# A change to a kernel

A Trainium2 kernel in Tile for eight cores. Each change is traced through the code before it is run; then its result is given, and at the end why.

## The inputs

From the reference program:

~~~python
D_MODEL = 1024
BATCH = 1
SEQ = 512
DEPTH = 2
CHUNK = 64
D_MIX = D_MODEL
GM_WIDTH = D_MIX // 2
GM_HEADS = 8
GM_HEAD_DIM = GM_WIDTH // GM_HEADS
GM_BLOCK = 128
SB_WIDTH = D_MIX - GM_WIDTH
SB_HEADS = 8
SB_HEAD_DIM = SB_WIDTH // SB_HEADS
SB_BLOCK = 128
IN_COLS = 2 * GM_WIDTH + 3 * SB_WIDTH
PEER_HEADS = 8
PEER_QUERY_DIM = 256
PEER_HALF = PEER_QUERY_DIM // 2
N_KEYS = 128
N_EXPERTS = N_KEYS * N_KEYS
PEER_TOPK = 16
PEER_BLOCK = 128
ADA_SCALE = 0.5
EPS = 1e-6
kernel_name = "hybrid_gmlp_stickbreaking_peer_adaln"
_drawn_inputs = setup_float32
def setup_float32(seed: int = 0) -> dict:
    key = jax.random.key(0)
    ks = jax.random.split(key, 20)
    f32 = jnp.float32
    nrm = lambda k, shape, s: jax.random.normal(k, shape, f32) * s
    L, D = DEPTH, D_MODEL
    return {
        "x": nrm(ks[0], (BATCH, SEQ, D), 1.0),
        "c": nrm(ks[1], (BATCH, D), 1.0),
        "ada_w": nrm(ks[2], (L, D, 6 * D), ADA_SCALE * D ** -0.5),
        "ada_b": nrm(ks[3], (L, 6 * D), 0.02),
        "norm_mix": 1.0 + nrm(ks[4], (L, D), 0.05),
        "norm_ffn": 1.0 + nrm(ks[5], (L, D), 0.05),
        "w_in": nrm(ks[6], (L, D, IN_COLS), D ** -0.5),
        "gm_ws": nrm(ks[7], (L, GM_HEADS, GM_BLOCK, GM_BLOCK), GM_BLOCK ** -0.5),
        "gm_bs": 1.0 + nrm(ks[8], (L, GM_HEADS, GM_BLOCK), 0.1),
        "gm_vnorm": 1.0 + nrm(ks[9], (L, GM_WIDTH), 0.05),
        "out_norm_a": 1.0 + nrm(ks[10], (L, GM_WIDTH), 0.05),
        "out_norm_b": 1.0 + nrm(ks[11], (L, SB_WIDTH), 0.05),
        "w_out": nrm(ks[12], (L, D_MIX, D), D_MIX ** -0.5),
        "peer_wq": nrm(ks[13], (L, D, PEER_HEADS * PEER_QUERY_DIM), D ** -0.5),
        "peer_k1": nrm(ks[14], (L, N_KEYS, PEER_HALF), PEER_HALF ** -0.5),
        "peer_k2": nrm(ks[15], (L, N_KEYS, PEER_HALF), PEER_HALF ** -0.5),
        "peer_u": nrm(ks[16], (L, N_EXPERTS, D), D ** -0.5),
        "peer_v": nrm(ks[17], (L, N_EXPERTS, D), PEER_HEADS ** -0.5),
        "final_norm": 1.0 + nrm(ks[18], (D,), 0.05),
    }
def setup_float32(seed=0):
    import zlib
    import numpy as np
    out = dict(_drawn_inputs(seed))
    spreads = {}
    factors = {'norm_ffn': 2.988, 'gm_vnorm': 4.664, 'out_norm_a': 3.31, 'out_norm_b': 3.27}
    for name, (base, spread) in spreads.items():
        noise = np.random.default_rng([zlib.crc32(name.encode()), seed]).standard_normal(out[name].shape)
        drawn = base * np.exp(spread * noise) if base else spread * noise
        out[name] = __import__('jax').numpy.asarray(drawn.astype(out[name].dtype))
    for name, factor in factors.items():
        out[name] = (out[name] * factor).astype(out[name].dtype)
    return out
def setup_inputs():
    return {k: jnp.asarray(v).astype(jnp.bfloat16) for k, v in setup_float32(0).items()}
~~~

## The kernel

This version passes the check below. Parts that the changes do not touch are left out, as marked.

~~~python
import heapq
import itertools
import concourse.bass as bass
from concourse import mybir
f32, bf, i32, u16 = mybir.dt.float32, mybir.dt.bfloat16, mybir.dt.int32, mybir.dt.uint16
AF = mybir.ActivationFunctionType
ALU = mybir.AluOpType
AX = mybir.AxisListType
W8 = ("core_a", "core_b", "hbm")
EPS = 1e-6
GROUPS = [list(range(8))]
L, D, NT = 2, 1024, 4
SKEW = 4.0
UX = 10
D0, D1, D2 = 3, 2, 1
PU0 = 15
PU1 = 15
HW = ("op", {"G": 1.11})
NACT, NEF, NEM, NGR = 3, 3, 2, 2
AHEAD = 3
RAW = 1
VWAIT = 11
NUN = 4
ADAEFF = 1.2
WARM = 65
UFIRST = True
D3 = 3
VW = 4
CP = ((0, 10, 20, 30), (40, 50, 60, 70))
VP = ((0, 10, 20, 30), (40, 50, 60, 70))
UP = ((0, 10, 20, 30), (40, 50, 60, 70))
def input_shard_spec():
    return {
        "gm_ws": (None, W8, None, None),
        "gm_bs": (None, W8, None),
        "gm_vnorm": (None, W8),
        "peer_wq": (None, None, W8),
        "peer_u": (None, W8, None),
        "peer_v": (None, W8, None),
    }
class Plan:
    LAT = 0.16
    def __init__(self, res):
        self.now, self.seq = 0.0, itertools.count()
        self.time, self.free_at, self.ready = [], {}, []
        self.res, self.blocked, self.events, self.waiters = dict(res), {}, set(), {}
    def spawn(self, gen, prio, at=None, pending=None):
        heapq.heappush(self.time, (self.now if at is None else at, next(self.seq), gen, prio, pending))
    def set(self, ev):
        self.events.add(ev)
        for gen, prio in self.waiters.pop(ev, []):
            self.spawn(gen, prio)
    def step(self, gen, prio, pending):
        while True:
            try:
                cmd, arg = pending or next(gen)
            except StopIteration:
                return
            pending = None
            if cmd == "op":
                self.ready.append((prio, next(self.seq), arg, gen))
                return
            if cmd == "wait":
                self.spawn(gen, prio, self.now + arg)
                return
            if cmd == "prio":
                prio = arg
            elif cmd == "get":
                if self.res[arg] > 0:
                    self.res[arg] -= 1
                else:
                    heapq.heappush(self.blocked.setdefault(arg, []), (prio, next(self.seq), gen))
                    return
            elif cmd == "put":
                if self.blocked.get(arg):
                    p, _, g = heapq.heappop(self.blocked[arg])
                    self.spawn(g, p)
                else:
                    self.res[arg] += 1
            elif cmd == "ev" and arg not in self.events:
                self.waiters.setdefault(arg, []).append((gen, prio))
                return
    def run(self):
        while self.time or self.ready:
            granted = True
            while granted:
                granted = False
                self.ready.sort(key=lambda r: r[:2])
                for n, (prio, _, opts, gen) in enumerate(self.ready):
                    free = [(c, e) for e, c in opts.items() if self.free_at.get(e, 0.0) <= self.now + 1e-9]
                    if free:
                        cost, eng = min(free, key=lambda f: (f[1] != "A", f))
                        del self.ready[n]
                        self.free_at[eng] = self.now + cost
                        heapq.heappush(self.time, (self.now + cost, next(self.seq), None, prio, None))
                        self.grant(gen, prio, eng, cost)
                        granted = True
                        break
            if not self.time:
                assert not self.ready
                break
            t, _, gen, prio, pending = heapq.heappop(self.time)
            self.now = max(self.now, t)
            if gen is not None:
                self.step(gen, prio, pending)
        assert not self.waiters and not any(self.blocked.values()), (self.waiters, self.blocked)
    def grant(self, gen, prio, eng, cost):
        try:
            nxt = gen.send(eng)
        except StopIteration:
            return
        self.spawn(gen, prio, self.now + cost + self.LAT, nxt)
def V(c):
    return "op", {"V": c}
def A(c):
    return "op", {"A": c}
def P(c):
    return "op", {"P": c}
def G(c):
    return "op", {"G": c}
def X(v, a):
    return "op", {"V": v, "A": a}
def VG(v, g):
    return "op", {"V": v, "G": g}
def GET(t):
    return "get", t
def PUT(t):
    return "put", t
def WAIT(d):
    return "wait", d
def EV(e):
    return "ev", e
def kernel(tc, ins, outs):
# ... lines 134 to 136 left out
    pid = sync.partition_id()
    plan = Plan({"pm": 4, "pu": 2, "pv": 2, "un": NUN, "ef": NEF, "em": NEM, "act": NACT, "gr": NGR, "DMA": 1,
                 "en": 1, "stick": 1, "mix": 2, "topk": 1, "gs": 1, "norm": 3, "pb": 2, "om": 1, "prm": 2})
    def cprio(l, j):
        return CP[l][j]
    with tc.sbuf_pool(name="const", bufs=1) as cp, \
# ... lines 143 to 145 left out
        def psum(shape, dt, tag, name):
            return pp.tile(shape, dt, tag=tag, bufs={"pu": 2, "pv": 2, "pm": 4}[tag], name=name)
        def pm(shape, dt=f32, name="pm"):
            return psum(shape, dt, "pm", name)
        warm = cp.tile([128, 1], f32, name="warm")
        vec.memset(warm[:], 0.0)
        act.activation(warm[:], warm[:], AF.Gelu_apprx_tanh)
        vrow = cp.tile([128, 128], bf, name="vrow")
# ... lines 154 to 156 left out
        def late_vectors():
            sync.dma_start(out=vrow2[0:16, :], in_=ins["norm_ffn"].rearrange("l (k p) -> (l k) p", p=128))
            sync.dma_start(out=vrow2[16:18, 0:64], in_=ins["out_norm_a"].rearrange("l (r c) -> r l c", c=64)[bass.ds(pid, 1), :, :])
            sync.dma_start(out=vrow2[16:18, 64:128], in_=ins["out_norm_b"].rearrange("l (r c) -> r l c", c=64)[bass.ds(pid, 1), :, :])
            sync.dma_start(out=vrow2[18:20, :], in_=ins["gm_bs"].rearrange("l h p -> (l h) p"))
            sync.dma_start(out=vrow2[20:28, :], in_=ins["final_norm"].rearrange("(k p) -> k p", p=128))
        vrow2 = cp.tile([64, 128], bf, name="vrow2")
        vec.memset(vrow2[:], 0.0)
        xin = wk.tile([128, 1024], bf, tag="un", bufs=NUN, name="xin")[0:64, 0:D]
        xsrc = ins["x"][0].rearrange("(j c i) d -> c j i d", j=4, c=8)
        def load_x():
            sync.dma_start(out=xin, in_=xsrc[bass.ds(pid, 1), :, :, :])
            sync.dma_start(out=vrow[8:20, :], in_=ins["ada_b"].rearrange("l (i r p) -> r (l i) p", r=8, p=128)[bass.ds(pid, 1), :, :])
        onesf = cp.tile([128, 128], f32, name="onesf")
        vec.memset(onesf[:], 1.0)
        identf = cp.tile([128, 128], f32, name="identf")
        pool_e.affine_select(out=identf[:], in_=onesf[:], pattern=[[-1, 128]], compare_op=ALU.is_equal,
                             fill=0.0, base=0, channel_multiplier=1)
        ident = cp.tile([128, 128], bf, name="ident")
        vec.tensor_copy(ident[:], identf[:])
        ones = cp.tile([128, 128], bf, name="ones")
        vec.memset(ones[:], 1.0)
        iota = cp.tile([128, 128], bf, name="iota")
        pool_e.iota(iota[:], pattern=[[1, 128]], base=0, channel_multiplier=0, allow_small_or_imprecise_dtypes=True)
        iota4 = cp.tile([128, 128, 4], bf, name="iota4")
        vec.tensor_copy(iota4[:], iota[:].unsqueeze(2).to_broadcast([128, 128, 4]))
        zer = cp.tile([128, 128], f32, name="zer")
        vec.memset(zer[:], 0.0)
        masknf = wk.tile([128, 128], f32, tag="h1", bufs=3, name="masknf")
        pool_e.affine_select(out=masknf[:], in_=zer[:], pattern=[[-1, 128]], compare_op=ALU.is_gt,
                             fill=-1e30, base=0, channel_multiplier=1)
        mhalf = cp.tile([128, 2], f32, name="mhalf")
        vec.memset(mhalf[:], -0.5)
        maskn = cp.tile([128, 128], bf, name="maskn")
        vec.tensor_copy(maskn[:], masknf[:])
        self32 = cp.tile([128, 16], f32, name="self32")
        vec.tensor_reduce(out=self32[:], in_=identf[:].rearrange("p (r i) -> p i r", i=16), axis=AX.X, op=ALU.add)
        sel = cp.tile([128, 16], bf, name="sel")
        vec.tensor_copy(sel[:], self32[:])
        issued = []
        def load(parts, depth, eff=1.0):
            yield GET("DMA")
            for nbytes, emit in parts:
                ins_ = emit()
                if ins_ is not None:
                    issued.append(ins_.ins)
                    if len(issued) > depth:
                        tc.add_manual_dep(issued[-1], issued[-1 - depth].name,
                                          mybir.DependencyInfo(mybir.DependencyClass.Sync, mybir.DependencyReason.DATA),
                                          reason="short DMA queues")
                dt = nbytes / 330e3 * eff
                yield WAIT(max(dt + 0.05, (dt + 2.0) / depth))
            yield PUT("DMA")
        adaw, w_in, w_out, wq, kT, wsT, vg = ({} for _ in range(7))
        uT, vt = {}, {}
        def load_ada(l, depth, parts):
            src = ins["ada_w"][l].rearrange("(k p) (i r c) -> r i p k c", p=128, i=6, r=8)
            for t in parts:
                a = wp.tile([128, 2, 8, 128], bf, tag=f"vt{4 * l + t}", bufs=1, name=f"adaw{l}_{t}")
                adaw[l, t] = a
                yield from load([(128 * 2048, lambda z=z: sync.dma_start(
                    out=a[:, z, :, :], in_=src[bass.ds(pid, 1), 2 * t + z, :, :, :])) for z in range(2)], depth, ADAEFF)
            if parts[0] == 0:
                plan.spawn(modulation(l, 0, 2), (0 if l == 0 else 500), plan.now + 2.0)
            if parts[-1] == 2:
                plan.spawn(modulation(l, 2, 6), (5 if l == 0 else 500), plan.now + 2.0)
        def load_in(l, depth):
            w = wp.tile([128, 8, 320], bf, tag="w_in", bufs=1, name=f"w_in{l}")
            src = ins["w_in"][l].rearrange("(k p) (g h c) -> g p k h c", p=128, g=5, h=8)
            for slot, g in enumerate((0, 1, 4, 2, 3)):
                if l == 0 and slot == 2:
                    yield EV(("sent", 0, 0))
                    yield WAIT(0.3)
                yield from load([(128 * 8 * 128, lambda: sync.dma_start(
                    out=w[:, :, slot * 64:slot * 64 + 64], in_=src[g, :, :, bass.ds(pid, 1), :]))], depth, 1.8)
            w_in[l] = w
            def small():
                vg[l] = wp.tile([128, 64], bf, tag="vg", bufs=2, name=f"vg{l}")
                sync.dma_start(out=vg[l][:], in_=ins["gm_vnorm"][l:l + 1, :].to_broadcast([128, 64]))
                wsr = wk.tile([128, 128], bf, tag="wsr", bufs=2, name=f"wsr{l}")
                sync.dma_start(out=wsr[:], in_=ins["gm_ws"][l, 0])
                plan.spawn(ws_transpose(l, wsr), 20, plan.now + 2.5)
            yield from load([(128 * 3 * 128, small)], depth)
        def ws_transpose(l, wsr):
            yield GET("pm")
            yield P(0.07)
            p = pm([128, 128], bf, "wsp")
            pe.transpose(p[:], wsr[:], ident[:])
            yield V(0.2)
            t = wp.tile([128, 128], bf, tag="wsT", bufs=2, name=f"wsT{l}")
            vec.tensor_copy(t[:], p[:])
            vec.memset(t[64:128, 0:64], 0.0)
            wsT[l] = t
            yield PUT("pm")
            plan.set(("mixw", l))
        def load_out(l, depth):
            wo = wp.tile([128, 1024], bf, tag="w_out", bufs=1, name=f"w_out{l}")
            so = ins["w_out"][l].rearrange("(ab r c) d -> ab r c d", ab=2, c=64)
            def emit():
                sync.dma_start(out=wo[0:64, :], in_=so[0, bass.ds(pid, 1), :, :])
                return sync.dma_start(out=wo[64:128, :], in_=so[1, bass.ds(pid, 1), :, :])
            yield from load([(128 * 2048, emit)], depth)
            w_out[l] = wo
            yield WAIT(2.0)
            plan.set(("w_out", l))
        def load_keys(l, depth):
            wq[l] = wp.tile([128, 8, 256], bf, tag="wq", bufs=1, name=f"wq{l}")
            src = ins["peer_wq"][l].rearrange("(k p) c -> p k c", p=128)
            yield from load([(128 * 2048, lambda z=z: sync.dma_start(out=wq[l][:, 4 * z:4 * z + 4, :], in_=src[:, 4 * z:4 * z + 4, :]))
                             for z in range(2)], depth)
            kr = []
            def emit2():
                for h, nm in enumerate(("peer_k1", "peer_k2")):
                    kr.append(wk.tile([128, 128], bf, tag="wsr", bufs=2, name=f"kr{l}{h}"))
                    sync.dma_start(out=kr[h][:], in_=ins[nm][l])
            yield from load([(128 * 512, emit2)], depth)
            plan.spawn(key_transpose(l, kr), 20, plan.now + 2.0)
        def key_transpose(l, kr):
            yield GET("pm")
            yield P(0.15)
            p = pm([128, 2, 128], bf, "wsp")
            for h in range(2):
                pe.transpose(p[:, h, :], kr[h][:], ident[:])
            yield X(0.25, 0.27)
            kT[l] = wp.tile([128, 2, 128], bf, tag="kT", bufs=2, name=f"kT{l}")
            vec.tensor_copy(kT[l][:], p[:])
            yield PUT("pm")
            plan.set(("keyw", l))
        def load_u(l, prio, depth, part):
            src = ins["peer_u"][l].rearrange("(e p) d -> p e d", p=128)
            for e in part:
                yield GET("un")
                un = wk.tile([128, 1024], bf, tag="un", bufs=NUN, name=f"un{l}_{e}")
                yield from load([(128 * 2048, lambda: sync.dma_start(out=un[:], in_=src[:, e, :]))], depth)
                plan.spawn(u_transpose(l, e, un, prio), prio, plan.now + 2.0)
        def u_transpose(l, e, un, prio):
            if l > 0 and e >= UX:
                yield EV(("u_free", l - 1, e))
            yield GET("pu")
            p = None
            for kk in range(2):
                yield P(0.27)
                if p is None:
                    p = psum([128, 8, 128], bf, "pu", "up")
                for k in range(4 * kk, 4 * kk + 4):
                    pe.transpose(p[:, k, :], un[:, 128 * k:128 * k + 128], ident[:])
            yield PUT("un")
            eng = yield X(0.6, 0.9)
            t = wp.tile([128, 8, 128], bf, tag=f"uT{e + 16 * (l > 0 and e < UX)}", bufs=1, name=f"uT{l}_{e}")
            (vec.tensor_copy if eng == "V" else act.copy)(t[:], p[:])
            uT[l, e] = t
            yield PUT("pu")
            plan.set(("uT", l, e))
        def load_v(l, depth, part=range(8)):
            src = ins["peer_v"][l].rearrange("(e p) d -> p e d", p=128)
            for e2 in part:
                if l > 0:
                    yield EV(("v_free", l - 1, e2))
                else:
                    yield EV(("ada", 0 if e2 < 4 else 1))
                t = wp.tile([128, 2, 1024], bf, tag=f"vt{e2}", bufs=1, name=f"vt{l}_{e2}")
                vt[l, e2] = t
                yield from load([(128 * 2048, lambda z=z: sync.dma_start(out=t[:, z, :], in_=src[:, 2 * e2 + z, :]))
                                 for z in range(2)], depth)
                plan.spawn(later(2.0, ("vt", l, e2)), 0)
        uses = {}
        def used(ev, n=NT):
            uses[ev] = uses.get(ev, 0) + 1
            if uses[ev] == n:
                plan.set(ev)
        def later(d, ev):
            yield WAIT(d)
            plan.set(ev)
        queued, triggers = [], []
        def behind(ins_, other):
            tc.add_manual_dep(ins_, other.name, mybir.DependencyInfo(mybir.DependencyClass.NoSync, mybir.DependencyReason.DATA),
                              reason="Pool's order")
        def in_order(bi):
            if queued:
                behind(bi.ins, queued[-1])
            queued.append(bi.ins)
        def exchange(dst, src, stream, **pat):
            with tc.collective(replica_groups=GROUPS, shared_outs=[dst], sems=1, stream=stream) as cc:
                (recv,) = cc.sems
                inc = cc.remote_dma_broadcast_einops(dst, src, remote_sem=recv, **pat)
                if len(triggers) >= AHEAD:
                    for signal in cc.barrier_signals[:1]:
                        behind(signal, triggers[-AHEAD])
                in_order(cc.triggers[-1])
                triggers.append(cc.triggers[-1].ins)
                cc.wait_inc(recv, inc, acquire=[dst])
        vcol = cp.tile([128, 64], f32, name="vcol")
        cact = cp.tile([128, 8], bf, name="cact")
        xt = [cp.tile([128, 8, 16], f32, name=f"x{j}") for j in range(NT)]
        mods = {}
        def vectors():
            yield WAIT(4.2)
            yield GET("pm")
            yield P(0.07)
            pvv = pm([128, 64], bf, "pvv")
            pe.transpose(pvv[:], vrow[0:64, :], ident[0:64, 0:64])
# ... lines 358 to 361 left out
            th = cp.tile([128, 8], f32, name="silu_t")
            act.activation(th[:], vcol[:, 0:8], AF.Tanh, scale=0.5)
            yield V(0.08)
            sil = cp.tile([128, 8], f32, name="sil")
            vec.scalar_tensor_tensor(sil[:], th[:], 1.0, vcol[:, 0:8], ALU.add, ALU.mult)
            yield V(0.08)
            vec.tensor_scalar(cact[:], sil[:], 0.5, None, ALU.mult)
            yield WAIT(0.0)
            plan.set("vec")
        def vectors2():
            yield WAIT(2.0)
            yield GET("pm")
            yield P(0.07)
            pvv = pm([128, 64], bf, "pvv")
            pe.transpose(pvv[:], vrow2[:], ident[0:64, 0:64])
            yield V(0.2)
            vec.tensor_copy(vcol[:, 36:64], pvv[:, 0:28])
            yield PUT("pm")
            plan.set("vec2")
        def tokens():
            yield WAIT(3.2)
            yield GET("pm")
            yield P(0.3)
# ... lines 385 to 387 left out
            for j in range(NT):
                yield V(0.2)
                vec.tensor_copy(xt[j][:], p[:, :, 16 * j:16 * j + 16])
                yield WAIT(0.0)
                plan.set(("x", j))
            yield PUT("pm")
        def modulation(l, i0, i1):
            yield EV("vec")
            n = i1 - i0
            yield GET("pm")
            yield P(8 * n * 0.03)
            p = pm([128, 8], f32, "pmod")
            for i in range(i0, i1):
                for k in range(8):
                    pe.matmul(p[:, i - i0:i - i0 + 1], lhsT=adaw[l, i // 2][:, i % 2, k, :],
                              rhs=cact[:, k:k + 1], start=(k == 0), stop=(k == 7))
            yield V(0.1)
            m = wk.tile([128, 4], f32, tag="msend", bufs=2, name=f"msend{l}_{i0}")
            vec.tensor_add(m[:, 0:n], p[:, 0:n], vcol[:, 8 + 6 * l + i0:8 + 6 * l + i1])
            yield PUT("pm")
            if i1 == 6:
                plan.set(("ada", l))
            me = cp.tile([128, 8, n], f32, name=f"mod{l}_{i0}")
            exchange(me[:], m[:, 0:n], "mod", repeat="R p f -> S p R f")
            plan.set(("sent", l, i0))
            yield WAIT(3.0 if l == 0 else 10.0)
            if i0 == 0:
                yield V(0.2)
                a1 = cp.tile([128, 8], f32, name=f"a1_{l}")
                vec.scalar_tensor_tensor(a1[:], me[:, :, 1], 1.0, vcol[:, 20 + 8 * l:28 + 8 * l], ALU.add, ALU.mult)
                mods[l] = dict(b1=me[:, :, 0], a1=a1[:])
                yield WAIT(0.0)
                plan.set(("mod", l))
            else:
                yield EV("vec2")
                yield EV(("mod", l))
                yield V(0.1)
                a2 = cp.tile([128, 8], f32, name=f"a2_{l}")
                vec.scalar_tensor_tensor(a2[:], me[:, :, 2], 1.0, vcol[:, 36 + 8 * l:44 + 8 * l], ALU.add, ALU.mult)
                mods[l].update(g1=me[:, :, 0], b2=me[:, :, 1], a2=a2[:], g2=me[:, :, 3])
                yield WAIT(0.0)
                plan.set(("mod2", l))
        def bc_k(ap, n):
            return ap.unsqueeze(1).to_broadcast([ap.shape[0], n, ap.shape[1]])
        def bc_in(ap, n):
            return ap.unsqueeze(2).to_broadcast([ap.shape[0], ap.shape[1], n])
        def rsqrt(ss, n, shape, nm, tag):
            yield V(0.08)
            x1 = wk.tile(shape, f32, tag="rs_x" + tag, bufs=3, name=f"rsx_{nm}")
            vec.tensor_scalar(x1[:], ss, 1.0 / n, EPS, ALU.mult, ALU.add)
            yield G(0.34 + 0.165 * shape[1])
            y = wk.tile(shape, f32, tag="rs_y" + tag, bufs=3, name=f"rsy_{nm}")
            in_order(pool_e.tensor_tensor(y[:], x1[:], mhalf[0:shape[0], 0:shape[1]], ALU.pow))
            return y[:]
        def spread(r, m, nm):
            yield G(0.3 * m)
            dg = wk.tile([16, m, 16], f32, tag=f"dg{m}", bufs=3, name=f"dg_{nm}")
            for i in range(m):
                in_order(pool_e.tensor_scalar(dg[:, i, :], identf[0:16, 0:16], r[:, i:i + 1], None, ALU.mult))
            yield GET("pm")
            yield P(0.12)
            p = pm([128, m, 16], f32, "prow")
            pe.matmul(p[:], lhsT=onesf[0:16, :], rhs=dg[:], start=True, stop=True)
            return p
        def rstd(src, n, nm):
            yield GET("norm")
            yield A(0.2)
            sq = wk.tile([128, 8, 16], bf, tag="xsq", bufs=3, name=f"xsq_{nm}")
# ... lines 456 to 464 left out
        def norm_h(l, j, a, b, tag):
            nm = f"{tag}{l}_{j}"
            h = wk.tile([128, 8, 16], bf, tag="h", bufs=3, name=f"h_{nm}")
            if a is not None:
                xa = wk.tile([128, 8, 16], f32, tag="h1", bufs=3, name=f"h1_{nm}")
# ... lines 470 to 478 left out
            else:
                h2 = wk.tile([128, 8, 16], f32, tag="h2", bufs=3, name=f"h2_{nm}")
# ... lines 481 to 487 left out
        def put_pm():
            yield PUT("pm")
        def scale_x(j, xa, a, done):
            yield V(0.2)
            vec.tensor_mul(xa[:], xt[j][:], bc_in(a, 16))
            yield WAIT(0.0)
            plan.set(done)
        def norm_ag(l, j, a, b, tag):
            nm = f"{tag}{l}_{j}"
            h = yield from norm_h(l, j, a, b, tag)
            yield GET("e" + tag)
            e = wk.tile([128, 8, 8, 16], bf, tag="e" + tag, bufs={"m": NEM, "f": NEF}[tag], name=f"e_{nm}")
            exchange(e[:], h[:], "ag" + tag + str(j % 2), repeat="R p k i -> S p R k i")
            yield WAIT(2.7)
            yield PUT("norm")
            return e
        def resid(j, p, g, nm, k0=0, k1=8):
            yield V(0.07 + 0.058 * (k1 - k0))
            t = wk.tile([128, 8, 16], f32, tag="res2", bufs=2, name=f"res_{nm}")
            vec.tensor_mul(t[:, k0:k1, :], p, bc_in(g[:, k0:k1], 16))
            vec.tensor_add(xt[j][:, k0:k1, :], xt[j][:, k0:k1, :], t[:, k0:k1, :])
        kT_s, sv_s = {}, {}
        def stick(l, j, hk, y, done):
            nm = f"{l}_{j}"
            if l not in kT_s:
                kT_s[l] = wk.tile([64, 512], bf, tag="kTs", bufs=2, name=f"kTs{l}")
# ... lines 514 to 521 left out
            qT = wk.tile([64, 128], bf, tag="qT", bufs=2, name=f"qT{nm}")
# ... lines 523 to 538 left out
            tht = wk.tile([128, 512], f32, tag="tht", bufs=1, name=f"tht{nm}")
# ... lines 540 to 542 left out
            keep = wk.tile([128, 512], f32, tag="keep", bufs=1, name=f"keep{nm}")
            if eng == "V":
                vec.tensor_scalar(keep[:, 0:Wd], tht[:, 0:Wd], -0.5, 0.5, ALU.mult, ALU.add)
            else:
                act.activation(keep[:, 0:Wd], tht[:, 0:Wd], AF.Copy, bias=0.5, scale=-0.5)
            cum = wk.tile([128, 516], f32, tag="cum", bufs=1, name=f"cum{nm}")
# ... lines 549 to 553 left out
            aw = wk.tile([128, 512], bf, tag="aw", bufs=2, name=f"aw{nm}")
# ... lines 555 to 561 left out
            aT = wk.tile([128, 512], bf, tag="aT", bufs=2, name=f"aT{nm}")
# ... lines 563 to 572 left out
            eng = yield X(0.13, 0.1)
            (vec.tensor_copy if eng == "V" else act.copy)(y[:, 64:128], pyb[:])
            yield PUT("pm")
            plan.set(done)
        def put_en(ev):
            yield EV(ev)
            yield PUT("en")
        def modulate(en, e, k, m, done):
            eng = yield X(0.26, 0.39)
            dst, src = en[:, k, :].rearrange("p (r i) -> p r i", i=16), e[:, :, k, :]
            if eng == "V":
                vec.tensor_scalar(dst, src, m["a1"][:, k:k + 1], m["b1"][:, k:k + 1], ALU.mult, ALU.add)
            else:
                act.activation(dst, src, AF.Identity, scale=m["a1"][:, k:k + 1], bias=m["b1"][:, k:k + 1])
            yield WAIT(0.0)
            plan.set(done)
        def half_ss(y, ss, ab, done):
            yield A(0.24)
            junk = wk.tile([128, 64], bf, tag="junk2", bufs=3, name="junk_y")
            act.activation(junk[:], y[:, 64 * ab:64 * ab + 64], AF.Square,
                           accum_out=ss[:, ab:ab + 1])
            plan.set(done)
        def mixer(l, j):
# ... lines 596 to 598 left out
            if raw:
                e = yield from norm_ag(l, j, None, None, "m")
                yield EV(("mod", l))
            else:
                yield EV(("mod", l))
                e = yield from norm_ag(l, j, mods[l]["a1"], mods[l]["b1"], "m")
# ... lines 605 to 607 left out
            y = wk.tile([128, 128], bf, tag="y", bufs=2, name=f"y{nm}")
            ss = wk.tile([128, 2], f32, tag="ss", bufs=2, name=f"ss{nm}")
# ... lines 610 to 613 left out
            en = wk.tile([128, 8, 128], bf, tag="en", bufs=1, name=f"en{nm}")
            if raw:
# ... lines 616 to 619 left out
                plan.spawn(stick(l, j, lambda k: en[:, k, :], y, ("stick", l, j)), n)
            else:
                eng = yield X(0.34, 0.95)
                (vec.tensor_copy if eng == "V" else act.copy)(
                    en[:].rearrange("p k (r i) -> p k r i", i=16), e[:].rearrange("p r k i -> p k r i"))
            yield GET("pm")
            yield P(0.8)
            puv = pm([128, 192], f32, "puv")
            for k in range(8):
                pe.matmul(puv[:], lhsT=en[:, k, :], rhs=w[:, k, 0:192], start=(k == 0), stop=(k == 7))
            used(("w_in_free", l), 2 * NT)
            if raw:
                plan.spawn(put_en(("k", l, j)), 0)
            else:
                yield PUT("en")
            yield A(0.16)
            guv = wk.tile([128, 128], f32, tag="guv", bufs=2, name=f"guv{nm}")
            act.activation(guv[:], puv[:, 0:128], AF.Gelu_apprx_tanh)
            yield V(0.13)
            sv = wk.tile([128, 64], bf, tag="sv", bufs=8, name=f"sv{nm}")
            vec.tensor_scalar(sv[:], puv[:, 128:192], 0.5, None, ALU.mult)
            sv_s[l, j] = sv
            yield PUT("pm")
            plan.set(("sv", l, j))
            yield A(0.24)
            junk = wk.tile([128, 64], f32, tag="junk", bufs=2, name=f"junk{nm}")
            ssv = wk.tile([128, 1], f32, tag="ssv", bufs=2, name=f"ssv{nm}")
            act.activation(junk[:], guv[:, 64:128], AF.Square, accum_out=ssv[:])
            rv = yield from rsqrt(ssv[:], 64, [128, 1], "v" + nm, "v")
            yield V(0.2)
            vh = wk.tile([128, 64], bf, tag="vh", bufs=2, name=f"vh{nm}")
            vec.scalar_tensor_tensor(vh[:], guv[:, 64:128], rv, vg[l][:], ALU.mult, ALU.mult)
            yield GET("pm")
            yield P(0.04)
            pz = pm([128, 64], f32, "pz")
            pe.matmul(pz[:], lhsT=wsT[l][:], rhs=vh[:], start=True, stop=True)
            yield V(0.2)
            vec.scalar_tensor_tensor(y[:, 0:64], pz[:], vcol[:, 54 + l:55 + l], guv[:, 0:64], ALU.add, ALU.mult)
            yield PUT("pm")
            plan.spawn(half_ss(y, ss, 0, ("ssa", l, j)), n)
            yield EV(("stick", l, j))
            plan.spawn(half_ss(y, ss, 1, ("ssb", l, j)), n)
            yield PUT("em")
            yield EV(("ssb", l, j))
            yield EV(("ssa", l, j))
            ssr = wk.tile([128, 8, 2], f32, tag="ssr", bufs=2, name=f"ssr{nm}")
            exchange(ssr[:], ss[:], "ss" + str(j % 2), repeat="R p f -> S p R f")
            yield WAIT(2.2)
            yield V(0.1)
            sst = wk.tile([128, 2], f32, tag="sst", bufs=2, name=f"sst{nm}")
            vec.tensor_reduce(out=sst[:], in_=ssr[:].rearrange("p r f -> p f r"), axis=AX.X, op=ALU.add)
            ry = yield from rsqrt(sst[:], 512, [128, 2], "y" + nm, "y")
            yield V(0.3)
            yn = wk.tile([128, 128], bf, tag="yn", bufs=2, name=f"yn{nm}")
            for ab in range(2):
                vec.tensor_scalar(yn[:, 64 * ab:64 * ab + 64], y[:, 64 * ab:64 * ab + 64], ry[:, ab:ab + 1], None, ALU.mult)
            yield GET("pm")
            yield P(0.07)
            py = pm([128, 128], bf, "py")
            pe.transpose(py[:], yn[:], ident[:])
            yield A(0.26)
            yT = wk.tile([128, 128], bf, tag="yT", bufs=2, name=f"yT{nm}")
            act.mul(yT[:], py[:], vcol[:, 52 + l:53 + l])
            yield PUT("pm")
            yield EV(("w_out", l))
            yield GET("om")
            om = wk.tile([128, 1024], bf, tag="om", bufs=1, name=f"om{nm}")
            for h in range(2):
                plan.spawn(out_part(l, yT, om, h, ("om", l, j, h)), n)
            for h in range(2):
                yield EV(("om", l, j, h))
            yield PUT("mix")
            yield GET("prm")
            prm = wk.tile([128, 1024], bf, tag="prm", bufs=2, name=f"prm{nm}")
            exchange(prm[:], om[:], "y" + str(j % 2), rearrange="R (S i) f -> S (R i) f")
            yield WAIT(2.9)
            yield PUT("om")
            yield GET("pm")
# ... lines 698 to 705 left out
        def out_part(l, yT, om, h, done):
            yield GET("pm")
            yield P(0.27)
            p = pm([128, 512], f32, "pop")
            pe.matmul(p[:], lhsT=yT[:], rhs=w_out[l][:, 512 * h:512 * h + 512], start=True, stop=True)
            used(("w_out_free", l), 2 * NT)
            eng = yield X(0.6, 0.48)
            (vec.tensor_copy if eng == "V" else act.copy)(om[:, 512 * h:512 * h + 512], p[:])
            yield PUT("pm")
            plan.set(done)
        def gate(l, j, e):
# ... lines 717 to 728 left out
            qs = wk.tile([128, 2, 128], bf, tag="qs", bufs=2, name=f"qs{nm}")
# ... lines 730 to 739 left out
            s = wk.tile([128, 2, 128], f32, tag="s", bufs=2, name=f"s{nm}")
            act.copy(s[:], psc[:])
            yield PUT("pm")
            vv = wk.tile([128, 2, 16], f32, tag="vv", bufs=2, name=f"vv{nm}")
            ii = wk.tile([128, 2, 16], u16, tag="ii", bufs=2, name=f"ii{nm}")
            s2 = wk.tile([128, 2, 128], f32, tag="s2", bufs=1, name=f"s2{nm}")
            yield V(0.42)
            for h in range(2):
                vec.max(vv[:, h, 0:8], s[:, h, :])
            yield V(0.82)
            for h in range(2):
# ... lines 751 to 754 left out
            for h in range(2):
                vec.max(vv[:, h, 8:16], s2[:, h, :])
            yield V(0.42)
            for h in range(2):
                vec.max_index(ii[:, h, 8:16], vv[:, h, 8:16], s2[:, h, :])
            yield V(0.42)
            cand = wk.tile([128, 16, 16], f32, tag="cand", bufs=1, name=f"cand{nm}")
            vec.tensor_add(cand[:], bc_in(vv[:, 0, :], 16), bc_k(vv[:, 1, :], 16))
            iib = wk.tile([128, 2, 16], bf, tag="iib", bufs=2, name=f"iib{nm}")
            vec.tensor_copy(iib[:], ii[:])
            cflat = cand[:].rearrange("p a b -> p (a b)")
            tv = wk.tile([128, 16], f32, tag="tv", bufs=2, name=f"tv{nm}")
            tp = wk.tile([128, 16], u16, tag="tp", bufs=2, name=f"tp{nm}")
            c2 = wk.tile([128, 256], f32, tag="c2", bufs=1, name=f"c2{nm}")
            yield V(0.34)
            vec.max(tv[:, 0:8], cflat)
            yield V(0.68)
            vec.match_replace(c2[:], tv[:, 0:8], cflat, -3.0e38)
            vec.max_index(tp[:, 0:8], tv[:, 0:8], cflat)
            yield V(0.34)
            vec.max(tv[:, 8:16], c2[:])
            yield V(0.48)
            vec.max_index(tp[:, 8:16], tv[:, 8:16], c2[:])
            dd = wk.tile([128, 16], f32, tag="dd", bufs=2, name=f"dd{nm}")
            vec.tensor_scalar(dd[:], tv[:], tv[:, 0:1], None, ALU.subtract)
            trip = wk.tile([128, 3, 16], bf, tag="trip", bufs=2, name=f"trip{nm}")
            plan.spawn(softmax(l, j, dd, trip), cprio(l, j), plan.now + 0.6)
            yield V(0.15)
            ab = wk.tile([128, 2, 16], u16, tag="ab", bufs=2, name=f"ab{nm}")
# ... lines 784 to 786 left out
            abf = wk.tile([128, 2, 16], bf, tag="abf", bufs=2, name=f"abf{nm}")
            vec.tensor_copy(abf[:], ab[:])
            eq = wk.tile([128, 2, 16, 16], bf, tag="eq", bufs=1, name=f"eq{nm}")
            pr = wk.tile([128, 2, 16, 16], bf, tag="pr", bufs=1, name=f"pr{nm}")
# ... lines 791 to 806 left out
            ts = wk.tile([16, 3, 128], bf, tag="ts", bufs=2, name=f"ts{nm}")
            act.copy(ts[:], pt[:])
            prr = wk.tile([128, 3, 16], bf, tag="prr", bufs=2, name=f"prr{nm}")
            exchange(prr[:], ts[:].rearrange("k q (s i) -> k q s i", i=16), "x" + str(j % 2), rearrange="R k q S i -> S (R k) q i")
            yield PUT("pm")
            yield WAIT(1.9)
            yield PUT("topk")
            yield GET("gs")
            gs = wk.tile([128, 8, 16, 16], bf, tag="gs", bufs=1, name=f"gs{nm}")
            done = []
            for q in range(4):
                oa = wk.tile([128, 128, 4], bf, tag="oa", bufs=2, name=f"oa{nm}{q}")
                ob = wk.tile([128, 128, 4], bf, tag="ob", bufs=2, name=f"ob{nm}{q}")
                tok = slice(4 * q, 4 * q + 4)
                yield V(0.335)
                vec.tensor_tensor(oa[:], iota4[:], bc_k(prr[:, 0, tok], 128), ALU.is_equal)
                plan.spawn(hot_weigh(oa, prr[:, 2, tok], ("oa", l, j, q)), cprio(l, j), plan.now + 0.4)
                yield V(0.335)
                vec.tensor_tensor(ob[:], iota4[:], bc_k(prr[:, 1, tok], 128), ALU.is_equal)
                plan.spawn(gate_rows(l, j, oa, ob, gs, q, ("g", l, j, q)), cprio(l, j), plan.now + 0.5)
            for q in range(4):
                yield EV(("g", l, j, q))
            yield GET("gr")
            gr = wk.tile([128, 8, 16, 16], bf, tag="gr", bufs=NGR, name=f"gr{nm}")
            exchange(gr[:], gs[:], "g" + str(j % 2), rearrange="R p S e i -> S p R e i")
            yield WAIT(3.2)
            yield PUT("gs")
            return gr
        def softmax(l, j, dd, trip):
            nm = f"{l}_{j}"
            yield A(0.11)
            tt = wk.tile([128, 16], f32, tag="tt", bufs=2, name=f"tt{nm}")
            act.activation(tt[:], dd[:], AF.Tanh, scale=0.5)
            yield V(0.08)
            den = wk.tile([128, 16], f32, tag="den", bufs=2, name=f"den{nm}")
            vec.tensor_scalar(den[:], tt[:], -1.0, 1.0, ALU.mult, ALU.add)
            yield V(0.17)
            rden = wk.tile([128, 16], f32, tag="rden", bufs=2, name=f"rden{nm}")
            vec.reciprocal(rden[:], den[:])
            yield V(0.09)
            ex = wk.tile([128, 16], f32, tag="ex", bufs=2, name=f"ex{nm}")
            se = wk.tile([128, 1], f32, tag="se", bufs=2, name=f"se{nm}")
            vec.scalar_tensor_tensor(ex[:], tt[:], 1.0, rden[:], ALU.add, ALU.mult, accum_out=se[:])
            yield V(0.08)
            rs = wk.tile([128, 1], f32, tag="rs", bufs=2, name=f"rs{nm}")
            vec.reciprocal(rs[:], se[:])
            yield V(0.14)
            vec.tensor_scalar(trip[:, 2, :], ex[:], rs[:], None, ALU.mult)
            yield WAIT(0.0)
            plan.set(("smax", l, j))
        def hot_weigh(oa, g, done):
            eng = yield HW
            if eng == "V":
                vec.tensor_mul(oa[:], oa[:], bc_k(g, 128))
            else:
                in_order(pool_e.tensor_mul(oa[:], oa[:], bc_k(g, 128)))
            yield WAIT(0.0)
            plan.set(done)
        def gate_rows(l, j, oa, ob, gs, q, done):
            yield EV(("oa", l, j, q))
            yield GET("pm")
            yield P(0.28)
            pg = pm([128, 4, 128], f32, "pg")
            for z in range(4):
                pe.matmul(pg[:, z, :], lhsT=ob[:, :, z], rhs=oa[:, :, z], start=True, stop=True)
            eng = yield X(0.6, 0.48)
            dst = gs[:, :, :, 4 * q:4 * q + 4].rearrange("p s e z -> p z (s e)")
            (vec.tensor_copy if eng == "V" else act.copy)(dst, pg[:])
            yield PUT("pm")
            plan.set(done)
        ats = {}
        def experts_in(l, j, e):
            yield GET("act")
            at = wk.tile([128, 16, 128], bf, tag="act", bufs=NACT, name=f"act{l}_{j}")
# ... lines 881 to 900 left out
        def experts_out(l, j, gr):
# ... lines 902 to 908 left out
            pb = wk.tile([128, 1024], bf, tag="pb", bufs=2, name=f"pb{nm}")
# ... lines 910 to 912 left out
            pr = wk.tile([128, 1024], bf, tag="prs", bufs=2, name=f"prs{nm}")
# ... lines 914 to 924 left out
            exchange(pr[:], pb[:], "p" + str(j % 2), rearrange="R (S i) f -> S (R i) f")
            yield WAIT(2.7)
            yield GET("pm")
            yield P(0.24)
# ... lines 929 to 934 left out
        def add_half(l, j, h, pb, pr):
# ... lines 936 to 938 left out
            exchange(pr[:, 512 * h:512 * h + 512], pb[:, 512 * h:512 * h + 512], "p" + str(h), rearrange="R (S i) f -> S (R i) f")
            yield WAIT(2.5)
            yield GET("pm")
            yield P(0.12)
# ... lines 943 to 948 left out
        def weigh(l, j, at, gr):
            for q in range(4):
                yield V(0.34)
                sl = at[:, 4 * q:4 * q + 4, :].rearrange("p e (r i) -> p e r i", i=16)
                vec.tensor_mul(sl, sl, gr[:, :, 4 * q:4 * q + 4, :].rearrange("p r e i -> p e r i"))
                yield WAIT(0.0)
                plan.set(("wa", l, j, q))
            yield PUT("gr")
        def half(l, j, h, at, pb):
            for q in range(4):
                yield EV(("wa", l, j, q))
            for e2 in range(VW):
                yield EV(("vt", l, e2))
            last = l == L - 1 and j == NT - 1
            if last and h:
# ... lines 964 to 966 left out
            for q in range(4):
                yield EV(("wa", l, j, q))
                for e2 in (2 * q, 2 * q + 1):
                    yield EV(("vt", l, e2))
                    yield P(0.53)
                    if p is None:
                        p = psum([128, 512], f32, "pv", "pv")
                    for e in (2 * e2, 2 * e2 + 1):
                        pe.matmul(p[:], lhsT=at[:, e, :], rhs=vt[l, e2][:, e % 2, 512 * h:512 * h + 512],
                                  start=(e == 0), stop=(e == 15))
                    if h == 1:
                        used(("v_free", l, e2))
            if last:
                plan.set(("pv", h))
            eng = yield X(0.6, 0.48)
            (vec.tensor_copy if eng == "V" else act.copy)(pb[:, 512 * h:512 * h + 512], p[:])
            yield PUT("pv")
            plan.set(("pb", l, j, h))
        od = out[0].rearrange("(j r i) d -> j (r i) d", j=4, r=8)
        def token_rstd(j):
            yield A(0.2)
            sq = wk.tile([128, 8, 16], bf, tag="xsq", bufs=3, name=f"xsq_m{L}_{j}")
# ... lines 989 to 999 left out
        def final(j):
# ... lines 1001 to 1003 left out
            h = wk.tile([128, 8, 16], bf, tag="h", bufs=3, name=f"h_m{L}_{j}")
            vec.tensor_mul(h[:], xt[j][:], bc_in(vcol[:, 56:64], 16))
            yield EV(("ss", j))
            fo = wk.tile([16, 8, 128], bf, tag="fo", bufs=1, name=f"fo{j}")
# ... lines 1008 to 1012 left out
            fa = wk.tile([128, D], bf, tag="prs", bufs=2, name=f"fa{j}")
            exchange(fa[:], fo[:].rearrange("p k c -> p (k c)"), "agm" + str(j % 2), repeat="R i f -> S (R i) f")
            yield WAIT(2.7)
            sync.dma_start(out=od[j], in_=fa[:])
            yield WAIT(2.0)
        def final_half(j, z, h, fo):
            yield GET("pm")
# ... lines 1020 to 1027 left out
            if eng == "V":
                vec.tensor_scalar(fo[:, 4 * z:4 * z + 4, :], p[:], fr[j], None, ALU.mult)
            else:
                act.mul(fo[:, 4 * z:4 * z + 4, :], p[:], fr[j])
            yield PUT("pm")
            plan.set(("fo", j, z))
        def chain(j):
            yield EV(("x", j))
            for l in range(L):
                n = l * NT + j
                yield "prio", cprio(l, j)
                yield from mixer(l, j)
                yield EV(("mod2", l))
                e = yield from norm_ag(l, j, mods[l]["a2"], mods[l]["b2"], "f")
                plan.spawn(experts_in(l, j, e), 1000 + UP[l][j])
                gr = yield from gate(l, j, e)
                yield from experts_out(l, j, gr)
            yield from final(j)
        def loads():
# ... lines 1047 to 1049 left out
            yield from load_in(0, 5)
            yield from load_ada(0, D0, (1, 2))
            yield from load([(16384, late_vectors)], D0)
            plan.spawn(loads_u0(), 0 if UFIRST else 2)
            yield WAIT(0.01)
            plan.spawn(vectors2(), 5)
            yield from load_out(0, D0)
            yield from load_keys(0, D0)
            if VWAIT:
                yield EV(("uT", 0, VWAIT))
            yield from load_v(0, D1, range(4))
            yield from load_ada(1, D1, (0, 1, 2))
            yield from load_v(0, D1, range(4, 8))
            plan.spawn(loads_u1(), 0)
            yield EV(("w_in_free", 0))
            yield from load_in(1, D1)
            yield EV(("w_out_free", 0))
            yield from load_out(1, D1)
        def loads_u0():
            yield from load_u(0, PU0, D0, range(16))
            yield from load_u(1, PU1, D0, range(UX))
        def loads_u1():
            yield from load_u(1, 1000, D2, range(UX, 16))
        def loads_k1():
            yield EV(("wq_free", 0))
            yield from load_keys(1, D2)
        def loads_v1():
            yield EV(("v_free", 0, 0))
            yield from load_v(1, D3)
        def keep_warm(t, until):
            yield GET("pv")
            if not until():
                d = psum([128, 512], f32, "pv", f"warm{t}")
                plan.spawn(warm_part(d, until, ("warm", t, 0)), 10 ** 6)
                plan.spawn(warm_part(d, until, ("warm", t, 1)), 10 ** 6, plan.now + 0.2)
                for h in range(2):
                    yield EV(("warm", t, h))
            yield PUT("pv")
        def warm_part(d, until, done):
            while not until():
                yield P(0.12)
                n = 128 if plan.now < 15.0 else 192
                pe.matmul(d[:, 0:n], lhsT=ones[:], rhs=iota4[:, 0:n // 4, :].rearrange("p a b -> p (a b)"), start=True, stop=True)
            plan.set(done)
        if WARM:
            plan.spawn(keep_warm(0, lambda: plan.now > WARM), 0, 1.0)
        plan.spawn(vectors(), 0)
        plan.spawn(loads(), 1)
        plan.spawn(loads_v1(), 0)
        plan.spawn(loads_k1(), 0)
        for j in range(NT):
            plan.spawn(chain(j), 10 * j, SKEW * j)
        with tc.manual_schedule(engines={mybir.EngineType.PE, mybir.EngineType.Activation, mybir.EngineType.DVE, mybir.EngineType.SP}):
            plan.run()
        print("planned", plan.now)
~~~

## The check

Each version is built for the chip and then run in the instruction-level simulator with its race detector on. The run must end, and the outputs must be finite and agree with the reference within bounds. A version can fail by a data race, a semaphore race, a deadlock, NaN or inf, wrong values, a read of memory that it has not written, or a refusal by the build. The simulator fills memory that was never written with NaN and refuses most reads of bytes that still belong to an earlier tile. Tile gives a tile its slot at its first write; tiles of one tag take their slots in the order in which the code first writes them, while other ready work may be reordered; a deadlock over slots is found when the kernel is built.

## Change 1, to the kernel above

~~~diff
--- before.py
+++ after.py
@@ -10,18 +10,19 @@
 EPS = 1e-6
 GROUPS = [list(range(8))]
 L, D, NT = 2, 1024, 4
-SKEW = 4.0
+SKEW = 8.0
 UX = 10
-D0, D1, D2 = 3, 2, 1
+D0, D1, D2 = 3, 2, 2
 PU0 = 15
 PU1 = 15
 HW = ("op", {"G": 1.11})
 NACT, NEF, NEM, NGR = 3, 3, 2, 2
 AHEAD = 3
 RAW = 1
-VWAIT = 11
+VWAIT = 8
 NUN = 4
-ADAEFF = 1.2
+ADAEFF = 1.85
+LATD = 2.9
 WARM = 65
 UFIRST = True
 D3 = 3
@@ -205,7 +206,7 @@
                                           mybir.DependencyInfo(mybir.DependencyClass.Sync, mybir.DependencyReason.DATA),
                                           reason="short DMA queues")
                 dt = nbytes / 330e3 * eff
-                yield WAIT(max(dt + 0.05, (dt + 2.0) / depth))
+                yield WAIT(max(dt + 0.1, (dt + 2.3) / depth))
             yield PUT("DMA")
         adaw, w_in, w_out, wq, kT, wsT, vg = ({} for _ in range(7))
         uT, vt = {}, {}
@@ -219,7 +220,7 @@
             if parts[0] == 0:
                 plan.spawn(modulation(l, 0, 2), (0 if l == 0 else 500), plan.now + 2.0)
             if parts[-1] == 2:
-                plan.spawn(modulation(l, 2, 6), (5 if l == 0 else 500), plan.now + 2.0)
+                plan.spawn(modulation(l, 2, 6), (5 if l == 0 else 500), plan.now + LATD)
         def load_in(l, depth):
             w = wp.tile([128, 8, 320], bf, tag="w_in", bufs=1, name=f"w_in{l}")
             src = ins["w_in"][l].rearrange("(k p) (g h c) -> g p k h c", p=128, g=5, h=8)
@@ -270,7 +271,7 @@
                     kr.append(wk.tile([128, 128], bf, tag="wsr", bufs=2, name=f"kr{l}{h}"))
                     sync.dma_start(out=kr[h][:], in_=ins[nm][l])
             yield from load([(128 * 512, emit2)], depth)
-            plan.spawn(key_transpose(l, kr), 20, plan.now + 2.0)
+            plan.spawn(key_transpose(l, kr), 20, plan.now + LATD)
         def key_transpose(l, kr):
             yield GET("pm")
             yield P(0.15)
@@ -288,7 +289,7 @@
                 yield GET("un")
                 un = wk.tile([128, 1024], bf, tag="un", bufs=NUN, name=f"un{l}_{e}")
                 yield from load([(128 * 2048, lambda: sync.dma_start(out=un[:], in_=src[:, e, :]))], depth)
-                plan.spawn(u_transpose(l, e, un, prio), prio, plan.now + 2.0)
+                plan.spawn(u_transpose(l, e, un, prio), prio, plan.now + LATD)
         def u_transpose(l, e, un, prio):
             if l > 0 and e >= UX:
                 yield EV(("u_free", l - 1, e))
@@ -318,7 +319,7 @@
                 vt[l, e2] = t
                 yield from load([(128 * 2048, lambda z=z: sync.dma_start(out=t[:, z, :], in_=src[:, 2 * e2 + z, :]))
                                  for z in range(2)], depth)
-                plan.spawn(later(2.0, ("vt", l, e2)), 0)
+                plan.spawn(later(LATD, ("vt", l, e2)), 0)
         uses = {}
         def used(ev, n=NT):
             uses[ev] = uses.get(ev, 0) + 1
~~~

### Trace

1. The diff, in order.
- `SKEW` 4.0 to 8.0: chain j is spawned at 8*j in the planner's time.
- `D2` 1 to 2: depth of the DMA chain for `load_u(1, 1000, D2, range(UX, 16))` and `load_keys(1, D2)`; tags `un`, `wq`, `wsr`.
- `VWAIT` 11 to 8: `loads` waits on `("uT", 0, 8)` before `load_v(0, D1, range(4))`; tags vt0 to vt3.
- `ADAEFF` 1.2 to 1.85: planned time of each `ada_w` piece.
- `LATD = 2.9`: a new name, read in five spawns.
- `load`: the planned wait becomes `max(dt + 0.1, (dt + 2.3) / depth)`.
- Second `modulation`, `key_transpose`, `u_transpose` and `later` start at 2.9 instead of 2.0.
No operand, shape, tile, PSUM bank or semaphore count is altered. What moves is the order in which `plan.run()` emits instructions, and with it the engine that an `X` operation gets and the number and width of the warm matmuls.

2. Names. `LATD` is set at module level beside `ADAEFF`, before any closure reads it. `later(LATD, ("vt", l, e2))` passes it as `d` to `WAIT(d)`. `plan.now + LATD` is a float, as before.

3. Can a shorter or longer planned wait let a transpose read `un` before its DMA lands? For these two instructions the planner's time orders emission only. The DMA `sync.dma_start(out=un[:], ...)` is emitted inside `load`, and `u_transpose` is spawned after it, so the write precedes the read in program order. Tile then makes the semaphore wait. The same holds for `kr`, `adaw` and `vt`. The planned latency cannot become a data race.

4. `D2` = 2. In `load`, `issued[-1]` gets a Sync dependency on `issued[-1 - depth]`, for depth 2 the DMA two places back. The list is in emission order and all these DMAs sit on SP, whose order is that same emission order, so the edge always points backward. The Trainium skill's DMA page says two DMAs on one queue are not ordered in completion; no two in-flight loads here share a destination, since each `un` tile has its own slot. The edge throttles and carries no correctness.

5. `un` slots. `NUN = 4`; `load_u` does `GET("un")`, and `u_transpose` does `PUT("un")` only after its eight transposes are emitted. `xin` takes a slot without a GET, so un0_0 to un0_2 take the other three and un0_3 takes the slot of `xin`. Its reader is the tokens transpose, whose lines are partly left out; it waits 3.2 and then needs PE, while the u loads follow `load_in(0, 5)` and `load_ada(0, D0, (1, 2))`. The reader is emitted well before.

6. Can `loads_u1` take all four `un` and strand `loads_u0`? For l = 1 and e >= 10, `u_transpose` holds `un` over `yield EV(("u_free", l - 1, e))`. That event is expected from layer 0's `experts_in` (partly left out), which needs uT(0, 0..15). If un0_15 were still unloaded when four such tiles were held, the planner would stop on its final assert. `VWAIT` = 8 starts `load_v` earlier, so this needs counting.

7. At uT(0, 8) ready, e = 9 and several more can already be in flight, as four slots exist. Before `loads_u1` is spawned, `loads` makes 4 + 3 + 4 = 11 `load` calls of two pieces each. A v piece costs dt = 262144/330e3 = 0.79, so max(0.89, 3.09/2) = 1.55, and a call about 3.1. A u load costs max(0.89, 3.09/3) = 1.03. `loads_u0` has priority 0 and `loads` 1, and `PUT("DMA")` grants the lowest blocked priority, so u gets at least about one turn per v call. Eleven turns cover e = 9..15, seven loads. The second `load_v` also waits for `("ada", 1)`, which lets u run further. Layer 0 is complete before `loads_u1` starts. Layer 1's e < 10 tiles may be delayed but use their own tags uT16 to uT25, and layer 0 does not need them.

8. `wsr` has two slots and no planner count. The order is wsr0, kr00, kr01, then layer 1's. kr01 needs wsr0's transpose emitted: `ws_transpose` starts 2.5 after `small`, while `load_ada`, vectors and `load_out` come before the keys, many units later. kr00 and kr01 are read by `key_transpose(0)` at +2.9; wsr1 waits for `("w_in_free", 0)`, after the last mixer's projections at about 24 or later. kr10 and kr11 wait for `("wq_free", 0)`, which is set in chain 3's first gate. The extra 0.9 is small against these gaps.

9. `vt` tags. `load_v(0, ...)` waits for `("ada", 0)` or `("ada", 1)`, set after the modulation matmuls are emitted, so vt0 to vt2 and vt4 to vt6 are read before they are reused, whatever `VWAIT` is. `load_v(1)` waits for `v_free`. Moving `VWAIT` cannot pass those events.

10. Does greater `SKEW` expose an uncounted tag? `oa` has bufs=2 and no GET. For q = 2, `vec.tensor_tensor(oa[:], ...)` needs the slot of q = 0, whose reader is the PE matmul in `gate_rows`, possibly emitted later because the Pool product takes 1.11. DVE then waits for PE. A cycle could come from a PE instruction emitted before that matmul that depends on a DVE instruction emitted after `oa` of q = 2. It is possible in principle and depends on the plan. A skew of 8 spreads the chains, with fewer foreign DVE and PE operations inside that window. No printed line shows the cycle, nor rules it out.

11. `prr` has bufs=2. `PUT("topk")` comes before `GET("gs")`, so the exchange into a third `prr` could be emitted before the first's last reader if gates bunch up. With chains 8 apart instead of 4, they bunch less. `y`, `ss`, `om`, `en`, `gr`, `act`, the mixer's `e` and the PSUM tags are held by GET until their last reader is emitted or are bounded by `mix`.

12. Early emission. `vectors` waits 4.2 and reads `vrow`, part of which `load_x` writes. The first lines of `loads` are left out, so where `load_x` sits is not shown. An `ada_w` piece now costs dt = 1.47, at least 1.57, so two take 3.14. If `load_x` stood behind them it would be emitted just before 3.2, so even that order holds, narrowly. `late_vectors` is emitted before `vectors2` is spawned. `vg`, `wsT` and `kT` are published through `mixw` and `keyw`.

13. Weighing. The forecast is a pass: the change retimes a planner whose events and counts, not its clock, guard the reuse of memory. The riskiest new order is the earlier `load_v` against the u loads, closed by priority 0 for `loads_u0` and by `yield EV(("ada", ...))`. What remains is a cycle over the uncounted `oa` slots, a possible deadlock at build that no printed line makes certain.

Verdict before the run: it passes the check (chance of passing: 79 in 100).

### Result

The version read memory that it had not written, or went out of bounds.

~~~text
concourse.bass_interp.WorkerFailure: Worker process crashed during simulation: 1 (exit code 1), 2 (exit code 1), 3 (exit code 1), 4 (exit code 1), 5 (exit code 1), 6 (exit code 1), 7 (exit code 1)
Worker 1 raised RuntimeError: Attempt to read data for sbuf tensor vcol_144 (id: 22) accessed memory that's uninitialized
(The other workers' errors are in this exception's `raised`, and on stderr.)
~~~

## Trying a fix

The message says that a read of SBUF tensor `vcol` met bytes never written. `vectors2` writes `vcol[:, 36:64]`. `mixer` reads `vcol[:, 54 + l:55 + l]` with `pz` and `vcol[:, 52 + l:53 + l]` with `yT`, and no printed line there waits for `"vec2"`; only the planner's clock put the write first. `vectors2` is spawned after `load_ada(0, D0, (1, 2))`, which loads four `ada_w` pieces. With `ADAEFF` 1.2 each took about 1.00, 4.0 together; with 1.85 and the new 0.1 each takes 1.57, 6.3 together. The transpose follows 2.0 later, likely after chain 0's `pz`. A repair can order emission by event. Waiting in `mixer` before `GET("pm")` covers both reads and keeps the retiming. The other printed late reader, `a2`, already waits; the final norm's read follows it.

~~~diff
--- before.py
+++ after.py
@@ -651,4 +651,5 @@
             vh = wk.tile([128, 64], bf, tag="vh", bufs=2, name=f"vh{nm}")
             vec.scalar_tensor_tensor(vh[:], guv[:, 64:128], rv, vg[l][:], ALU.mult, ALU.mult)
+            yield EV("vec2")
             yield GET("pm")
             yield P(0.04)
~~~

The event is set only after the copy into `vcol[:, 36:64]` is emitted, so both reads follow it in program order and Tile adds the semaphore wait. The mixer holds no `pm` for `pz` while it waits, and `vectors2` needs only `pm`, so no planner cycle appears. The small delay of chain 0 shifts later emission. A slot cycle over `oa`, or a second read before its write in left-out lines, could still show. Chance of passing: 83 in 100.

The patched version passed the check.

The pass confirms that a missing wait for `"vec2"` in `mixer` was the fault; it does not show which chain or which of the two reads came first. The patch cures it and keeps every retiming. It gives up the overlap of the `pz` matmul, which reads no `vcol`, with a pending `"vec2"`; a wait just before the `y[:, 0:64]` operation would keep that. The patched version was not run on a chip.

## Why change 1 failed

The deciding rule comes from the code: emission order follows the planner's time unless an event is awaited, and Tile can make a read wait only for a write emitted before it. Before the change only shorter planned loads kept the copy in front of the mixer's reads. That chain 0 in layer 0 read first is inferred; its start is 0 under either `SKEW`. A chip would be harmed: the read takes whatever SBUF holds in place of the `gm_bs` column.

The trace in hindsight. Step 12 stopped short. It checked that `late_vectors` is emitted before `vectors2` is spawned, the order of the producers, and never listed the readers of `vcol[:, 36:64]`. Comparing the printed `EV`s of the mixer with `yield EV("vec2")` in `modulation` shows a read ordered by time alone, just as the waits before `late_vectors` grow.

Step 13 rested the pass on events and counts that "guard the reuse of memory"; that leaves out a first write, and this one was guarded by the clock alone. Nor does it cover all reuse: step 8 itself finds no planner count on `wsr` and rests kr01's reuse of wsr0's slot on planned gaps. Its statements that the riskiest new order is the earlier `load_v` and that only the `oa` cycle remains are therefore false. Step 1 also miscounts: the diff reads `LATD` in four spawns, not five. Step 3's "The planned latency cannot become a data race" is true, but it does not exclude this fault. A read emitted before the write, on bytes that no earlier tile has used, races with nothing and still finds bytes that were never written. For that, the reader can stand after the write in the same generator, be spawned after the write or come after a wait for its event.

Step 10's `oa` cycle was not what this run met. The patch does not touch those lines, so the patched version still has that pattern, and it built.

To carry over. When a change alters planned delays in a planner that emits instructions in its own time order, list every reader of each late-written constant. Check that the reader stands after the write in the same generator, that it is spawned after the write is emitted, or that it, or something that must come before it, awaits the event set after the write.
